# A change to a kernel

A Trainium2 kernel in raw Bass. Each change is traced through the code before it is run; then its result is given, and at the end why.

## The inputs

From the reference program:

~~~python
D_MODEL = 1024
BATCH = 1
SEQ = 2048
DEPTH = 1
CTX_LEN = 256
GRID_W = 64
D_MIX = D_MODEL
CHUNK = 128
EPS = 1e-6
RET_HEADS = 4
RET_WIDTH = D_MIX // 2
RET_DK = RET_WIDTH // RET_HEADS
RET_DV = RET_WIDTH // RET_HEADS
ROPE_BASE = 10000.0
SSD_WIDTH = D_MIX - RET_WIDTH
SSD_HEADDIM = 64
SSD_HEADS = SSD_WIDTH // SSD_HEADDIM
SSD_GROUPS = 2
SSD_HPG = SSD_HEADS // SSD_GROUPS
SSD_STATE = 128
SSD_CONV = 5
SSD_CONV_CH = SSD_WIDTH + 2 * SSD_GROUPS * SSD_STATE
D_PROJ = 4 * RET_WIDTH + SSD_WIDTH + SSD_CONV_CH + 2 * SSD_HEADS
MOE_GROUPS = 4
EXPERTS_PER_GROUP = 8
N_EXPERTS = MOE_GROUPS * EXPERTS_PER_GROUP
TOP_K = 2
D_EXPERT = D_MODEL // 2
MOE_BLOCK = 128
kernel_name = "hybrid_retention_ssd_hmoe_prefix_dit"
~~~

The reference program's inputs, by name, type and shape:

~~~text
x: float32 [1, 2048, 1024]
c: float32 [1, 1024]
ctx: float32 [1, 256, 1024]
c_ctx: float32 [1024]
w_mod: float32 [1, 1024, 6144]
b_mod: float32 [1, 6144]
norm_pre_mix: float32 [1, 1024]
norm_post_mix: float32 [1, 1024]
norm_pre_ffn: float32 [1, 1024]
norm_post_ffn: float32 [1, 1024]
w_in: float32 [1, 1024, 3600]
w_out: float32 [1, 1024, 1024]
ret_decay_f: float32 [1, 4]
ret_decay_b: float32 [1, 4]
ret_gn_w: float32 [1, 512]
ssd_conv_w: float32 [1, 5, 1024]
ssd_conv_b: float32 [1, 1024]
ssd_dt_bias_f: float32 [1, 8]
ssd_dt_bias_b: float32 [1, 8]
ssd_a_log_f: float32 [1, 8]
ssd_a_log_b: float32 [1, 8]
ssd_d: float32 [1, 8]
ssd_norm_w: float32 [1, 512]
moe_w_rg: float32 [1, 1024, 4]
moe_b_rg: float32 [1, 4]
moe_w_re: float32 [1, 4, 1024, 8]
moe_b_re: float32 [1, 4, 8]
moe_w_gate: float32 [1, 32, 1024, 512]
moe_w_up: float32 [1, 32, 1024, 512]
moe_w_down: float32 [1, 32, 512, 1024]
~~~

## The kernel

This version passes the check below. Parts that the changes do not touch are left out, as marked.

~~~python
import math
from contextlib import ExitStack
import numpy as np
import concourse.bass as bass
from concourse import mybir
F32 = mybir.dt.float32
I32 = mybir.dt.int32
F32R = mybir.dt.float32r
U32 = mybir.dt.uint32
ALU = mybir.AluOpType
ACT = mybir.ActivationFunctionType
AX = mybir.AxisListType.X
P = 128
D = 1024
KD = D // P
SEQ = 2048
CTX = 256
NT = (SEQ + CTX) // P
NCT = CTX // P
NL = SEQ // P
RH = 4
RW = 512
SH = 8
# ... lines 24 to 29 left out
NG = 4
EPG = 8
NE = 32
DE = 512
STRIDE = SEQ
SKIP = 1 << 20
IDS = 3
# ... lines 37 to 41 left out
    def __init__(self, sem, per=1, credit=0):
        self.sem, self.per, self.credit = sem, per, credit
    def at(self, turn, n=None):
        return turn * self.per + (self.credit + (self.per if n is None else n))
# ... lines 46 to 48 left out
    def sem(self, slot):
        return self.sems[slot]
    def at(self, use):
        return use * (16 * self.dmas) + (16 * self.dmas + self.credit)
# ... lines 53 to 60 left out
    def counter(self, name, per=1, credit=0):
        return Counter(self.semaphore(name), per, credit)
    def landing(self, name, slots=1, dmas=1, credit=0):
# ... lines 64 to 68 left out
    def sb(self, name, shape, dt=F32, stack=None, side="left"):
        return (stack or self.keep).enter_context(self.nc.sbuf_tensor(name, shape, dt, side=side))
    def at(self, name, shape, offset, dt=F32):
        return self.nc.alloc_sbuf_tensor_at(name, shape, dt, offset=offset)
    def places(self, offset):
        taken = [-(-offset // 32) * 32]
        def place(name, shape, dt=F32):
            here = taken[0]
            taken[0] += -(-4 * math.prod(shape[1:]) // 32) * 32
            return self.at(name, shape, here, dt)
# ... lines 79 to 91 left out
        "ident": kit.sb("ident", [P, P]),
# ... lines 93 to 108 left out
        "tri": kit.sb("tri", [P, 5, P], side="right"),
        "wn": kit.sb("wn", [P, KD], side="right"),
        "dcol": kit.sb("skip_by_channel", [P, 8], side="right"),
        "slots": kit.sb("slots", [P, 2, NL], I32, side="right"),
# ... lines 113 to 118 left out
        "mod": kit.sb("mod", [P, 4, D]),
# ... lines 120 to 123 left out
def tile_of(dram, t, lo=None, hi=None):
# ... lines 125 to 131 left out
def front(nc, kit, io, g, dram):
    NGR = NT // 2
    LAST_TURN = NGR - 1
    NB = 6
# ... lines 136 to 153 left out
    FREED = {"ch0": 1, "ch1": 3, "z": 5}
# ... lines 155 to 171 left out
    with ExitStack() as st:
        wh, wl = g["w_high"], g["w_low"]
# ... lines 174 to 190 left out
        place = kit.places(nc.sbuf_top)
# ... lines 192 to 196 left out
        place = kit.places(rope_at)
        both = place("c_both", [P, KD, P])
        ones = place("ones", [P, 1])
        place = kit.places(g["w_high_at"] - 3 * KD * 512 * 4)
        msums = place("mod_sums", [P, 2, 2, 2 * P])
        rows = place("mod_rows", [P, len(MODS), 512])
        place = kit.places(g["w_high_at"])
# ... lines 204 to 206 left out
        bias = place("dt_bias", [P, 2, SH])
# ... lines 208 to 212 left out
        place = kit.places(g["w_low_at"])
# ... lines 214 to 216 left out
        place = kit.places(under)
# ... lines 218 to 239 left out
        summed = kit.counter("mod_columns_summed")
# ... lines 241 to 262 left out
        wls = kit.counter("w_low_ready")
# ... lines 264 to 281 left out
        part = kit.counter("mod_part_sum")
# ... lines 283 to 366 left out
            sp.dma_start(g["ident"][:, :], io["ident"]).then_inc(ident_in.sem(0), 16)
# ... lines 368 to 470 left out
                    sp.dma_start(dram["mod"][:, n * D:(n + 1) * D], mrow[:]).then_inc(mod_out.sem(0), 16)
# ... lines 472 to 485 left out
            nc.gpsimd.tensor_tensor(halves[:], g["ident"][0:32, 0:16], g["ident"][0:32, 16:32], ALU.add).then_inc(halved.sem, 1)
# ... lines 487 to 494 left out
        def _(act):
# ... lines 496 to 502 left out
            def modulate(t, j):
# ... lines 504 to 510 left out
                for k in range(KD):
                    m = nc.scalar.activation(hraw[:, k], xT[:, k], ACT.Identity,
                                             bias=g["cols"][:, 0, k, c:c + 1], scale=g["cols"][:, 1, k, c:c + 1])
# ... lines 514 to 540 left out
            def modulate_half(half):
                act.wait_ge(cols.sem, cols.at(half))
                for k in range(4 * half, 4 * half + 4):
                    m = nc.scalar.activation(hraw[:, k], xT[:, k], ACT.Identity,
                                             bias=g["cols"][:, 0, k, 1:2], scale=g["cols"][:, 1, k, 1:2])
# ... lines 546 to 584 left out
            first, second, third = (pieces_of(c) for c in FREED)
# ... lines 586 to 655 left out
        def _(pe):
            ident = g["ident"][:, :]
# ... lines 658 to 676 left out
            def products(p, s, o):
                c, j = OUTS[p][o]
                bank = acc[:, o % NB]
                if c in LAST:
                    pe.wait_ge(wls.sem, LAST[c])
                else:
                    pe.wait_ge(fls.sem, SPLIT_FIRST[c])
                if c[:2] == "ch":
                    for b in range(2):
                        w = slice((2 * j + b) * P, (2 * j + b + 1) * P)
                        for k in range(KD):
                            for n, (a, h) in enumerate(((wh, hh), (wh, hl), (wl, hh))):
                                m = nc.tensor.matmul(bank[:, b * 2 * P:(b + 1) * 2 * P], a[:, PLACE[c], k, w], h[:, s, k], start=(k == 0 and n == 0), stop=(k == KD - 1 and n == 2))
                    return m
                if c == "dt":
                    for k in range(KD):
                        for n, h in enumerate((hh, hl)):
                            m = nc.tensor.matmul(bank[0:32, 0:2 * P], wdt[:, k], h[:, s, k], start=(k == 0 and n == 0), stop=(k == KD - 1 and n == 1))
                    return m
                span = slice(j * P, (j + 1) * P)
                for k in range(KD):
                    for n, (h, high_) in enumerate(((hh, True), (hh, False), (hl, True))):
                        m = nc.tensor.matmul(bank, h[:, s, k, span], (wh if high_ else wl)[:, PLACE[c], k], start=(k == 0 and n == 0), stop=(k == KD - 1 and n == 2))
                return m
            def turn_rows(bank, lo, hi):
                nc.tensor.transpose(acc[:, bank, 0:hi - lo], crow[lo:hi, :], g["ident"][lo:hi, lo:hi]).then_inc(c_turned.sem, 1)
# ... lines 703 to 712 left out
                    m = nc.tensor.matmul(acc[:, SUMS + i // 2, at:at + 2], rows[:, i, b * P:(b + 1) * P], g["ident"][:, 0:65:64], start=True, stop=True)
# ... lines 714 to 765 left out
                        m = nc.tensor.matmul(two[:, d, n * NS:(n + 1) * NS], g["tri"][:, tri], da[:, d].rearrange("p t h -> p (t h)"), start=True, stop=True)
# ... lines 767 to 774 left out
                    m = nc.tensor.matmul(two[0:1, half], g["tri"][:, 4, 0:1], macc[:, n % 2, half * 512:(half + 1) * 512], start=True, stop=True)
# ... lines 776 to 789 left out
        def _(dve):
# ... lines 791 to 804 left out
            products = [0]
# ... lines 806 to 832 left out
            def row_sums(n):
                i = BY_DVE[n]
                for k in range(KD):
                    if k % 4 == 0:
                        dve.wait_ge(wm_in.sem(2 * i + k // 4), wm_in.at(0))
                    for c in range(2):
                        part, scale, to = wm[i][:, k, 2 * P:4 * P], g["csil"][:, c, k:k + 1], msums[:, n, c]
# ... lines 840 to 907 left out
            first, second, third = (pieces_of(c) for c in FREED)
# ... lines 909 to 918 left out
            def part_sum(m):
                n, k = m // KD, m % KD
                dve.wait_ge(slab_in.sem(m % 2), slab_in.at(m // 2))
                to, scale = macc[:, n % 2], g["csil"][:, 0, k:k + 1]
# ... lines 923 to 949 left out
            def step(ins):
# ... lines 951 to 983 left out
            def weights():
                dve.wait_ge(tabs.sem, 2)
                for d in range(2):
                    w = g["E"][:, :, 3 * d + 1, :]
                    m = V.tensor_tensor(w, w, dt_dt[:, :, d], ALU.mult)
                m.then_inc(tabs.sem, 1)
# ... lines 990 to 1022 left out
def states(nc, kit, io, g, dram):
    TURNS = NT + NCT
    with ExitStack() as st:
# ... lines 1026 to 1030 left out
        sb = kit.sb("s_sb", [P, 2, 2, 512], stack=st)
# ... lines 1032 to 1057 left out
        def _(sp):
# ... lines 1059 to 1067 left out
        def _(pool):
# ... lines 1069 to 1082 left out
        def _(pe):
# ... lines 1084 to 1089 left out
                    m = nc.tensor.transpose(xT[:, s, c * P:(c + 1) * P], uc[:, ring[1], c], g["ident"][:, :])
# ... lines 1091 to 1093 left out
                    m = nc.tensor.transpose(bT[:, s, c * P:(c + 1) * P], uc[:, ring[1], 4 + c], g["ident"][:, :])
# ... lines 1095 to 1106 left out
        def _(act):
# ... lines 1108 to 1114 left out
                    act.dma_start(tile_of(dram["sb"], tile), state[:, s].rearrange("p a b -> p (a b)")).then_inc(s_out.sem(s), 16)
# ... lines 1116 to 1119 left out
        def _(dve):
# ... lines 1121 to 1139 left out
def mixing(nc, kit, io, g, dram):
    with ExitStack() as st:
# ... lines 1142 to 1145 left out
        sb = kit.sb("m_sb", [P, 2, 2, 512], stack=st)
# ... lines 1147 to 1167 left out
        bank = kit.ps("m_bank", [P, 8, 512], st)
# ... lines 1169 to 1180 left out
        prod = kit.counter("m_products", 3, credit=3)
# ... lines 1182 to 1207 left out
        zeroed = kit.counter("m_zeroed")
# ... lines 1209 to 1217 left out
        def there(t):
            return not isinstance(t, int) or 0 <= t < NL
# ... lines 1220 to 1222 left out
        def _(sp):
# ... lines 1224 to 1239 left out
                sp.dma_start(sb[:, s].rearrange("p a b -> p (a b)"), tile_of(dram["sb"], tile)).then_inc(sb_in.sem(s), 16)
# ... lines 1241 to 1248 left out
            sp.dma_start(g["mod"][:].rearrange("p a b -> p (a b)"), dram["mod"].to_broadcast([P, 4 * D])).then_inc(mod_in.sem(0), 16)
# ... lines 1250 to 1268 left out
        def _(pool):
# ... lines 1270 to 1274 left out
                nc.gpsimd.tensor_tensor(by(dav[:, d], SH), g["tri"][:, 2 * d].unsqueeze(1).to_broadcast([P, SH, P]),
                                        heads(tile_row(g["dd"], t + NCT, 2 + d), P), ALU.mult).then_inc(davs.sem, 1)
# ... lines 1277 to 1303 left out
        def _(pe):
            for x in (turned, prod, yret, yssd, upr, ups):
                pe.sem_inc(x.sem, x.credit)
            ident = g["ident"][:, :]
# ... lines 1308 to 1375 left out
                            m = nc.tensor.matmul(bank[:, 5 + half], g["tri"][:, 1 + 2 * d], dav[:, d, half * 512:(half + 1) * 512], start=(d == 0), stop=(d == 1))
# ... lines 1377 to 1379 left out
        def _(act):
            for x in (left, exps, ssq, yrs, yssdn):
                act.sem_inc(x.sem, x.credit)
            def steps(t):
                act.wait_ge(gate.sem, gate.at(t - 1))
                for h in range(SH):
                    m = nc.scalar.activation(G[:, h], g["tri"][:, 0], ACT.Identity,
                                             scale=g["dd"][:, bass.ds(t + NCT, 1), 0, h:h + 1].rearrange("p a b -> p (a b)"),
                                             bias=g["dd"][:, bass.ds(t + NCT, 1), 1, h:h + 1].rearrange("p a b -> p (a b)"))
                m.then_inc(spreads.sem, 1)
            def body(t, use, s):
# ... lines 1391 to 1411 left out
                if there(t):
                    act.wait_ge(ssd_gated.sem, ssd_gated.at(t))
                    nc.scalar.activation(sq[:], t1[:], ACT.Square, accum_out=rs[:, 4:5]).then_inc(ssq.sem, 1)
                if there(t + 1):
                    act.wait_ge(prod.sem, prod.at(t + 1))
                    nc.scalar.activation(L[:].rearrange("p h n -> p (h n)"), bank[:, 5:7].rearrange("p a b -> p (a b)"), ACT.Exp).then_inc(exps.sem, 1)
                if there(t):
                    act.wait_ge(rstd.sem, rstd.at(t, 2))
                    act.wait_ge(y_out.sem(s), y_out.at(use - 1))
                    nc.scalar.activation(yc[:, s, 512:D], t1[:], ACT.Copy, scale=rs[:, 5:6]).then_inc(yssdn.sem, 1)
# ... lines 1422 to 1424 left out
                    if s:
                        act.wait_ge(w_out_in.sem(0), w_out_in.at(0))
                        act.wait_ge(wn_whole.sem, wn_whole.at(0))
                        row = g["w_out"][:, bass.ds(use, 1), :].rearrange("p o f -> p (o f)")
                        nc.scalar.activation(row, row, ACT.Copy, scale=g["wn"][:, bass.ds(use, 1)]).then_inc(w_scaled.sem, 1)
# ... lines 1430 to 1433 left out
        def _(dve):
# ... lines 1435 to 1439 left out
            for c in range(4):
                nc.vector.tensor_scalar(skip[:, c], g["ident"][:, :], g["dcol"][:, c:c + 1], None, ALU.mult).then_inc(skips.sem, 1)
            def body(t, use, s):
                if there(t):
                    tile = t + NCT
                    dve.wait_ge(spreads.sem, spreads.at(t))
                    dve.wait_ge(prod.sem, prod.at(t, 2))
                    nc.vector.tensor_tensor(G[:].rearrange("p (c r) n -> p c r n", c=SG), G[:].rearrange("p (c r) n -> p c r n", c=SG),
                                            bank[:, 7, 0:SG * P].rearrange("p (c n) -> p c n", c=SG).unsqueeze(2).to_broadcast([P, SG, SH // SG, P]), ALU.mult).then_inc(gate.sem, 1)
# ... lines 1449 to 1458 left out
                    nc.vector.tensor_tensor(g["sf"][:, 1 - s, 0], sd[:, 0], bank[:, 4], ALU.add).then_inc(news.sem, 1)
# ... lines 1460 to 1467 left out
                if there(t):
# ... lines 1469 to 1476 left out
                    nc.vector.tensor_tensor(g["sf"][:, 1 - s, 1], sd[:, 1], bank[:, 7], ALU.add).then_inc(news.sem, 1)
                    dve.wait_ge(ysum.sem, ysum.at(t, 2))
                    nc.vector.tensor_tensor(t3[:], t3[:], t2[:], ALU.add).then_inc(ysum.sem, 1)
                    dve.wait_ge(yssd.sem, yssd.at(t, 2))
                    dve.wait_ge(ysum.sem, ysum.at(t, 3))
                    nc.vector.tensor_tensor(t3[:], t3[:], bank[:, 1], ALU.add).then_inc(ysum.sem, 1)
                if there(t + 1):
# ... lines 1484 to 1487 left out
                    dve.wait_ge(prod.sem, prod.at(t + 1, 1))
                    nc.vector.tensor_tensor(sT[:], bank[:, 4], g["DT"][:].rearrange("p h n -> p (h n)"), ALU.mult).then_inc(sTs.sem, 1)
            turns(dve, body)
def residual(nc, kit, io, g, dram):
    with ExitStack() as st:
        w = g["w_out"]
        kit.fill("r_fill_first", 2048, st)
        wh = kit.sb("r_w_high", [P, KD, D], F32R, stack=st)
        wl = kit.sb("r_w_low", [P, KD, D], F32R, stack=st)
        wr = kit.sb("r_wr", [P, KD, NG + NE], stack=st)
        br = kit.sb("r_br", [P, NG + NE], stack=st)
        y, x = g["r_y"], g["r_x"]
        kit.fill("r_fill", 512, st)
        yT = kit.sb("r_yT", [P, 2, 2, KD, P], F32R, stack=st)
        hT = kit.sb("r_hT", [P, 2, KD, P], stack=st)
# ... lines 1503 to 1506 left out
        h2 = kit.sb("r_h2", [P, 2, D], stack=st)
        pT = kit.ps("r_pT", [P, KD, P], st)
        py = kit.ps("r_py", [P, 2, 2, 512], st)
# ... lines 1510 to 1516 stand in the diff
        spare = kit.sb("o_one_up", [P, P], stack=st)
        l8 = kit.sb("o_l8", [P, 2, EPG], stack=st)
# ... lines 1519 to 1560 stand in the diff
        x1_out = kit.landing("r_x1_out", 2, credit=16)
        h2_out = kit.landing("r_h2_out", 2, credit=16)
        whs = kit.counter("r_w_high_ready")
        wls = kit.counter("r_w_low_ready")
        yTt = kit.counter("r_y_transposed")
        yTh = kit.counter("r_yT_high_ready")
        yTl = kit.counter("r_yT_low_ready")
        prod = kit.counter("r_product")
# ... lines 1569 to 1574 left out
        yns = kit.counter("r_y_normed")
        x1s = kit.counter("r_x1_ready")
        h2m = kit.counter("r_h2_scaled")
        h2s = kit.counter("r_h2_ready")
        hTt = kit.counter("r_h_transposed", credit=1)
        hTs = kit.counter("r_hT_ready")
        lgp = kit.counter("r_logits_product", credit=1)
# ... lines 1582 to 1588 stand in the diff
        @block.sync
        def _(sp):
            for s in range(2):
# ... lines 1592 to 1601 left out
            sp.dma_start(iota[:], io["iota8"]).then_inc(o_in.sem(0), 16)
            sp.dma_start(row[:], io["tokens"]).then_inc(o_in.sem(0), 16)
            one = w_l.sem(0)
            sp.dma_start(wr[:, :, 0:NG], io["moe_w_rg"].rearrange("o (k p) n -> p (o k) n", p=P)).then_inc(one, 16)
            for n in range(NG):
                sp.dma_start(wr[:, :, NG + n * EPG:NG + (n + 1) * EPG], io["moe_w_re"][0, n].rearrange("(k p) e -> p k e", p=P)).then_inc(one, 16)
            sp.dma_start(br[:, 0:NG], io["moe_b_rg"].to_broadcast([P, NG])).then_inc(one, 16)
            sp.dma_start(br[:, NG:NG + NE], io["moe_b_re"].rearrange("o g e -> o (g e)").to_broadcast([P, NE])).then_inc(one, 16)
            for t in range(2, NL):
# ... lines 1611 to 1614 left out
                if 3 <= t < 9:
                    if t == 3:
                        sp.wait_ge(wls.sem, wls.at(KD - 1))
                    third, n = divmod(t - 3, 2)
                    load_sixth(sp, io, g["e_raw"], 0, third, n, g["e_w_in"].sem(third))
        @block.gpsimd
        def _(pool):
            nc.gpsimd.memset(none[:, :, 0], SKIP).then_inc(zeroed.sem, 1)
# ... lines 1623 to 1629 stand in the diff
            pool.wait_ge(spared.sem, spared.at(0))
            for part in dram["ids"].rearrange("(q p n) o -> q p (n o)", q=4, p=P):
# ... lines 1632 to 1657 stand in the diff
        def _(pe):
# ... lines 1659 to 1664 stand in the diff
                    if there(t - 2):
                        pe.wait_ge(hTs.sem, hTs.at(t - 2))
                    elif there(t):
                        pe.wait_ge(yTl.sem, yTl.at(t))
                    for k in range(KD):
# ... lines 1670 to 1686 stand in the diff
                        pe.wait_ge(yTl.sem, yTl.at(t + 1))
                    else:
                        pe.wait_ge(hTs.sem, hTs.at(t - 2))
# ... lines 1690 to 1717 stand in the diff
                    nc.scalar.activation(sq[:], x1[:, 1 - s], ACT.Square, accum_out=ss[:, 1:2]).then_inc(ssq_x.sem, 1)
                    act.dma_start(tile_of(dram["x1"], t - 1), x1[:, 1 - s]).then_inc(x1_out.sem(1 - s), 16)
                if there(t + 1):
                    act.wait_ge(yTt.sem, yTt.at(t + 1))
                    if there(t - 1):
                        act.wait_ge(prod.sem, prod.at(t - 1))
                    nc.scalar.activation(yT[:, 1 - s, 0], pT[:], ACT.Copy).then_inc(yTh.sem, 1)
# ... lines 1725 to 1730 stand in the diff
                        act.wait_ge(ssq_x.sem, ssq_x.at(t - 1))
                        act.wait_ge(yns.sem, yns.at(t - 1))
                    nc.scalar.activation(sq[:], py[:, s].rearrange("p a b -> p (a b)"), ACT.Square, accum_out=ss[:, 0:1]).then_inc(ssq_y.sem, 1)
                if there(t - 1):
                    act.wait_ge(hTt.sem, hTt.at(t - 1))
# ... lines 1736 to 1748 stand in the diff
                act.wait_ge(h2_out.sem(s), h2_out.at(NL // 2 - 1))
        @block.vector
        def _(dve):
            dve.sem_inc(lgs.sem, lgs.credit)
            V = nc.vector
            done = [0]
            def link(ins):
                done[0] += 1
                ins.then_inc(step.sem, 1)
                dve.wait_ge(step.sem, done[0])
            def choose_group(r):
                s = r % 2
# ... lines 1761 to 1767 stand in the diff
                V.tensor_tensor(l8[:, s, 0:NG], pl[:, 0:NG], br[:, 0:NG], ALU.add).then_inc(lgs.sem, 1)
                V.tensor_tensor(le[:].rearrange("p a b -> p (a b)"), pl[:, NG:NG + NE], br[:, NG:NG + NE], ALU.add).then_inc(lgs.sem, 1)
# ... lines 1770 to 1777 stand in the diff
                s = r % 2
# ... lines 1779 to 1813 stand in the diff
                    dve.wait_ge(yTh.sem, yTh.at(t + 1))
                    nc.vector.tensor_tensor(yT[:, 1 - s, 1], pT[:], yT[:, 1 - s, 0].bitcast(F32), ALU.subtract).then_inc(yTl.sem, 1)
                if isinstance(t, int) and t == -1:
                    for k in range(KD):
                        dve.wait_ge(whs.sem, whs.at(k))
                        nc.vector.tensor_tensor(wl[:, k], w[:, k], wh[:, k].bitcast(F32), ALU.subtract).then_inc(wls.sem, 1)
                if there(t - 1):
                    dve.wait_ge(rstd_x.sem, rstd_x.at(t - 1))
                    dve.wait_ge(h2_out.sem(1 - s), h2_out.at(use + (s - 2)))
                    dve.wait_ge(hTt.sem, hTt.at(t - 3)) if there(t - 3) else None
# ... lines 1824 to 1829 stand in the diff
                        dve.wait_ge(x1s.sem, x1s.at(t - 1))
                    nc.vector.scalar_tensor_tensor(out=yn[:], in0=py[:, s].rearrange("p a b -> p (a b)"), scalar=ss[:, 2:3], in1=g["mod"][:, 0], op0=ALU.mult, op1=ALU.mult).then_inc(yns.sem, 1)
                    dve.wait_ge(yns.sem, yns.at(t))
                    dve.wait_ge(x_in.sem(s), x_in.at(use))
                    dve.wait_ge(x1_out.sem(s), x1_out.at(use - 1))
# ... lines 1835 to 1849 stand in the diff
    src = ("moe_w_gate", "moe_w_up")[n]
    if third < 2:
        to = raw[:, third].rearrange("p (k n f) -> p k n f", k=KD, n=2)[:, :, n]
        eng.dma_start(to, io[src][0, bass.ds(e, 1), :, third * 256:(third + 1) * 256].rearrange("o (k p) f -> p (o k) f", p=P)).then_inc(landed, 16)
    else:
        to = raw[:, third, n * THIRD // 2:(n + 1) * THIRD // 2].rearrange("p (k f) -> p k f", k=2)
        eng.dma_start(to, io["moe_w_down"][0, bass.ds(e, 1), n * 256:(n + 1) * 256].rearrange("o (k p) f -> p (o k) f", p=P)).then_inc(landed, 16)
# ... lines 1857 to 1859 left out
def experts(nc, kit, io, g, dram):
    MAXB = NL
    HALF = THIRD // 2
    with ExitStack() as st:
        raw = g["e_raw"]
        kit.fill("e_fill_first", 2048, st)
        wh = kit.sb("e_w_high", [P, 3, THIRD], F32R, stack=st)
        wl = kit.sb("e_w_low", [P, 3, THIRD], F32R, stack=st)
        ids = kit.sb("e_ids", [P, IDS], I32, stack=st)
# ... lines 1869 to 1874 left out
        hT = kit.sb("e_hT", [P, 2, DE // P, P], F32R, stack=st)
# ... lines 1876 to 1888 left out
        wls = kit.counter("e_w_low_ready", 6, credit=6)
# ... lines 1890 to 1896 left out
        hTs = kit.counter("e_hT_high_ready", 2, credit=2)
# ... lines 1898 to 1904 left out
        def over_blocks(eng, body, enter=None):
# ... lines 1906 to 1909 left out
            def one(following):
                body(eng.snap(count, min_val=0, max_val=2 * NE), eng.snap(at, min_val=0, max_val=NE * STRIDE - P), following)
                eng.reg_add(count, count, 1)
                eng.reg_add(at, at, P)
            def expert(e, following):
                blocks = eng.value_load(g["blocks"][0:1, bass.ds(e, 1)], min_val=1, max_val=MAXB)
                eng.reg_mov(at, e * STRIDE)
                if enter:
                    enter(e)
                if following is None:
# ... lines 1920 to 1927 left out
            with eng.Fori(0, NE - 1) as e:
                expert(e, e + 1)
            expert(NE - 1, None)
            return count
        @block.sync
        def _(sp):
            def load(e):
                for third in range(3):
                    sp.wait_ge(wls.sem, wls.at(e - 1, 2 * third + 2))
                    load_third(sp, io, raw, e, third, w_in.sem(third))
            sp.wait_ge(x_in.sem(0), x_in.at(0))
            with sp.Fori(1, NE // 4) as e:
# ... lines 1940 to 1942 left out
            with sp.Fori(NE // 4, NE) as e:
# ... lines 1944 to 1950 left out
        def _(pool):
# ... lines 1952 to 1965 left out
            def scatter(b):
                pool.wait_ge(held_on.sem, held_on.at(b))
                pool.sem_inc(junk.sem, 1)
                pool.wait_ge(ya.sem, ya.at(b - 3))
                pool.wait_ge(yd.sem, yd.at(b - 3))
                pool.wait_ge(none.sem, none.at(0))
                pool.sem_inc(junk.sem, 1)
                pool.indirect_dma_start(dram["ys"], bass.IndirectOffsetOnAxis(ap=held[:, 0, 1:2], axis=0), y[:], None, compute_op=ALU.add).then_inc(y_out.sem(0), 16)
# ... lines 1974 to 1981 left out
                pool.dma_start(ids[:], dram["ids"][bass.ds(row, P), :]).then_inc(ids_in.sem(0), 16)
# ... lines 1983 to 2009 left out
        def _(pe):
            for x_ in (xTt, prodG, hTt, prodY):
                pe.sem_inc(x_.sem, x_.credit)
            ident = g["ident"][:, :]
# ... lines 2014 to 2068 left out
                nc.tensor.matmul(pG[:, 0], ident, g["mod"][:, 0, 0:512], start=True, stop=True)
# ... lines 2070 to 2072 left out
        def _(act):
# ... lines 2074 to 2079 left out
            def high(e, third):
                act.wait_ge(w_in.sem(third), w_in.at(e))
                for n in range(2):
                    part = slice(n * HALF, (n + 1) * HALF)
# ... lines 2084 to 2109 left out
        def _(dve):
# ... lines 2111 to 2119 left out
            def low(e, third):
                for n in range(2):
                    part = slice(n * HALF, (n + 1) * HALF)
# ... lines 2123 to 2156 left out
def combine(nc, kit, io, g, dram):
    GROUP = 2
    with ExitStack() as st:
# ... lines 2160 to 2171 left out
        def _(sp):
# ... lines 2173 to 2179 left out
        def _(act):
# ... lines 2181 to 2186 left out
        def _(pool):
# ... lines 2188 to 2192 left out
        def _(dve):
            def gain(t):
                dve.wait_ge(ssq.sem, ssq.at(t))
                nc.vector.tensor_tensor(yy[:, t], yy[:, t], g["mod"][:, 3], ALU.mult).then_inc(gained.sem, 1)
# ... lines 2197 to 2204 left out
def program(nc, io):
    kit = Kit(nc)
    g = globals_of(kit)
    def scratch(name, shape):
        return nc.dram_tensor(name, shape, F32).ap()
    dram = {
# ... lines 2211 to 2220 left out
        "ids": nc.dram_tensor("tokens_sorted", (NE * STRIDE, IDS), I32).ap(),
# ... lines 2222 to 2224 left out
    for part in ("w_high", "w_low"):
# ... lines 2226 to 2291 left out
~~~

## The check

Each version is built for the chip and then run in the instruction-level simulator with its race detector on. The run must end, and the outputs must be finite and agree with the reference within bounds. A version can fail by a data race, a semaphore race, a deadlock, NaN or inf, wrong values, a read of memory that it has not written, or a refusal by the build. The simulator fills memory that was never written with NaN and refuses most reads of bytes that still belong to an earlier tile. The race detector takes semaphore waits and drains, with what follows from them, as order. Queue order serves between TensorE's matmuls and transposes, except in the row-tile case below; on another engine it does not order a compute instruction's write after an earlier compute instruction's read, whatever the distance. It also counts as data races, when nothing orders them, two engines on one PSUM bank and 32-partition quadrant, reads included; two matmuls from different row tiles of one tiling mode into one bank and quadrant; and two Pool instructions in which different Q7 cores both read or both write the same 16 partitions, the cores being counted from each operand's start partition. A wait on an engine's compute instruction covers its earlier compute instructions. Most reads of SBUF or PSUM bytes last written under another tensor's name are refused, padding included.

## Change 1, to the kernel above

~~~diff
--- before.py
+++ after.py
@@ -1510,7 +1510,7 @@
         pl = kit.ps("r_pl", [P, 512], st)
         pr = kit.ps("r_pr", [P, 512], st)
         iota = kit.sb("o_iota", [P, EPG], stack=st)
-        first = kit.sb("o_first_slot", [P, NE], stack=st)
+        number = kit.sb("o_expert_number", [P, NE], stack=st)
         row = kit.sb("o_row", [P, NL], I32, stack=st)
         token = kit.sb("o_token", [P, NL, 2, IDS], I32, stack=st)
         none = kit.sb("o_none", [P, NE * STRIDE // P // 4, IDS], I32, stack=st)
@@ -1519,42 +1519,39 @@
         le = kit.sb("o_le", [P, NG, EPG], stack=st)
         m8 = kit.sb("o_m8", [P, EPG], stack=st)
         i8 = kit.sb("o_i8", [P, EPG], U32, stack=st)
-        fg = kit.sb("o_fg", [P, 1], stack=st)
+        fg8 = kit.sb("o_group_first", [P, 1], stack=st)
         og = kit.sb("o_og", [P, NG], stack=st)
         w32 = kit.sb("o_w32", [P, NG, EPG], stack=st)
         s8 = kit.sb("o_s8", [P, EPG], stack=st)
         v8 = kit.sb("o_v8", [P, 2, EPG], stack=st)
         j8 = kit.sb("o_j8", [P, EPG], U32, stack=st)
-        fe = kit.sb("o_fe", [P, 2], stack=st)
-        o8 = kit.sb("o_o8", [P, 2, EPG], stack=st)
+        gl = kit.sb("o_two_experts", [P, 2], stack=st)
         oh = kit.sb("o_oh", [P, 2, 2, NE], stack=st)
         both = kit.sb("o_both", [P, 2, NE], stack=st)
-        summed = kit.sb("o_summed", [P, NE], stack=st)
+        summed = kit.sb("o_summed", [P, 3, NE], stack=st)
         d4 = kit.sb("o_d4", [P, 2, NG], stack=st)
         e4 = kit.sb("o_e4", [P, 2, NG], stack=st)
         den = kit.sb("o_den", [P, 2, 1], stack=st)
         ex = kit.sb("o_ex", [P, 2, 1], stack=st)
         dn = kit.sb("o_dn", [P, 1], stack=st)
-        rank = kit.sb("o_rank", [P, NE], stack=st)
         wr2 = kit.sb("o_wr2", [P, 2, NE], stack=st)
         sl = kit.sb("o_sl", [P, 2], stack=st)
+        nf = kit.sb("o_counts", [1, NE], stack=st)
         nb = kit.sb("o_nb", [1, NE], I32, stack=st)
         o_in = kit.landing("o_const_in", dmas=2)
         spare_in = kit.landing("o_spare_in")
-        ruled = kit.counter("o_const_ready", 9)
+        ruled = kit.counter("o_const_ready", 10)
         ids_init = kit.landing("o_ids_init", dmas=4)
         ids_out = kit.landing("o_ids_out", dmas=2)
         zeroed = kit.counter("o_zeroed", 5)
         spared = kit.counter("o_spare_rows_set")
         step = kit.counter("o_step")
+        chosen = kit.counter("o_chosen")
+        ranks_read = kit.counter("o_ranks_read")
+        placed = kit.counter("o_placed")
         asked = kit.counter("o_exp_done", 2)
         ranked = kit.counter("o_ranked")
         counted = kit.counter("o_counted")
-        NA, NB, RANK_READ = 15, 8, 5
-        def chosen_at(r, k):
-            return r * NA + max(r - 1, 0) * NB + k
-        def placed_at(r, k):
-            return min(r + 2, NL) * NA + r * NB + k
         w_l = kit.landing("r_w_in", dmas=NG + 3)
         y_in = kit.landing("r_y_in", 2)
         x_in = kit.landing("r_x_in", 2)
@@ -1582,7 +1579,7 @@
         lgs = kit.counter("r_logits_ready", 2, credit=2)
         block = st.enter_context(nc.Block())
         def turns(eng, body):
-            for t in range(-1, NL + 4):
+            for t in range(-1, NL + 1):
                 body(t, t // 2, t % 2)
         def there(t):
             return 0 <= t < NL
@@ -1623,7 +1620,7 @@
             nc.gpsimd.memset(none[:, :, 2], 0).then_inc(zeroed.sem, 1)
             for s in range(2):
                 nc.gpsimd.memset(l8[:, s], -3.0e38).then_inc(zeroed.sem, 1)
-            nc.gpsimd.memset(summed[:], 0.0).then_inc(zeroed.sem, 1)
+            nc.gpsimd.memset(summed[:, 0], 0.0).then_inc(zeroed.sem, 1)
             pool.wait_ge(zeroed.sem, zeroed.at(0))
             pool.wait_ge(spare_in.sem(0), spare_in.at(0))
             nc.gpsimd.tensor_scalar(none[:, :, 1], spare[:], float(SEQ - 1), None, ALU.add).then_inc(spared.sem, 1)
@@ -1632,26 +1629,34 @@
                 pool.dma_start(part, none[:].rearrange("p n o -> p (n o)")).then_inc(ids_init.sem(0), 16)
             pool.wait_ge(o_in.sem(0), o_in.at(0))
             for n in range(NG):
-                nc.gpsimd.tensor_scalar(first[:, n * EPG:(n + 1) * EPG], iota[:], float(STRIDE), float(n * EPG * STRIDE), ALU.mult, ALU.add).then_inc(ruled.sem, 1)
+                nc.gpsimd.tensor_scalar(number[:, n * EPG:(n + 1) * EPG], iota[:], float(n * EPG), None, ALU.add).then_inc(ruled.sem, 1)
+            pool.wait_ge(ruled.sem, ruled.at(0, NG))
+            nc.gpsimd.tensor_scalar(summed[0:1, 0], number[0:1, :], float(STRIDE), None, ALU.mult).then_inc(ruled.sem, 1)
             nc.gpsimd.tensor_scalar(g["spare"][:], row[:, 0:1], SEQ, None, ALU.add).then_inc(ruled.sem, 1)
             for k in range(2):
                 nc.gpsimd.tensor_scalar(token[:, :, k, 0], row[:], 0, None, ALU.add).then_inc(ruled.sem, 1)
                 nc.gpsimd.tensor_scalar(token[:, :, k, 1], row[:], 0, None, ALU.add).then_inc(ruled.sem, 1)
+            def scatter(r):
+                if r == 0:
+                    pool.wait_ge(ids_init.sem(0), ids_init.at(0))
+                    pool.wait_ge(ruled.sem, ruled.at(0))
+                pool.wait_ge(placed.sem, placed.at(r))
+                for k in range(2):
+                    pool.indirect_dma_start(dram["ids"], bass.IndirectOffsetOnAxis(ap=g["slots"][:, k, r:r + 1], axis=0), token[:, r, k], None).then_inc(ids_out.sem(0), 16)
             def body(t, use, s):
                 if there(t - 1):
                     pool.wait_ge(ssq_x.sem, ssq_x.at(t - 1))
                     rstd_root(nc, g, pool, eps_x, t - 1, 1, ss[:, 3:4], ss[:, 1:2], D).then_inc(rstd_x.sem, 1)
-                if there(t - 4):
-                    r = t - 4
-                    if r == 0:
-                        pool.wait_ge(ids_init.sem(0), ids_init.at(0))
-                        pool.wait_ge(ruled.sem, ruled.at(0))
-                    pool.wait_ge(step.sem, placed_at(r, NB))
-                    for k in range(2):
-                        pool.indirect_dma_start(dram["ids"], bass.IndirectOffsetOnAxis(ap=g["slots"][:, k, r:r + 1], axis=0), token[:, r, k], None).then_inc(ids_out.sem(0), 16)
+                if there(t - 4) and t < NL:
+                    scatter(t - 4)
                 if there(t):
                     pool.wait_ge(ssq_y.sem, ssq_y.at(t))
                     rstd_root(nc, g, pool, eps_y, t, 1, ss[:, 2:3], ss[:, 0:1], D).then_inc(rstd_y.sem, 1)
+                if t == NL - 1:
+                    scatter(NL - 4)
+                if t == NL:
+                    for r in range(NL - 3, NL):
+                        scatter(r)
             turns(pool, body)
             pool.wait_ge(ids_out.sem(0), ids_out.at(NL - 1))
         @block.tensor
@@ -1659,6 +1664,43 @@
             for x_ in (hTt, lgp):
                 pe.sem_inc(x_.sem, x_.credit)
             ident = g["ident"][:, :]
+            def products(t, s):
+                if there(t - 2):
+                    pe.wait_ge(yns.sem, yns.at(t - 2))
+                pe.wait_ge(yTh.sem, yTh.at(t))
+                pe.wait_ge(yTl.sem, yTl.at(t))
+                for k in range(KD):
+                    if t == NL - 1 and k == KD - 2:
+                        ranks(t - 3)
+                    pe.wait_ge(wls.sem, wls.at(k))
+                    for part, with_ in ((0, wh), (0, wl), (1, wh)):
+                        for n in range(2):
+                            m = nc.tensor.matmul(py[:, s, n], yT[:, s, part, k], with_[:, k, n * 512:(n + 1) * 512], start=(k == 0 and part == 0 and with_ is wh),
+                                                 stop=(k == KD - 1 and part == 1))
+                m.then_inc(prod.sem, 1)
+            def logits(r):
+                pe.wait_ge(w_l.sem(0), w_l.at(0))
+                pe.wait_ge(hTs.sem, hTs.at(r))
+                pe.wait_ge(lgs.sem, lgs.at(r - 1))
+                for k in range(KD):
+                    m = nc.tensor.matmul(pl[:, 0:NG + NE], hT[:, r % 2, k], wr[:, k], start=(k == 0), stop=(k == KD - 1))
+                m.then_inc(lgp.sem, 1)
+            def ranks(r):
+                pe.wait_ge(chosen.sem, chosen.at(r))
+                if r:
+                    pe.wait_ge(ranks_read.sem, ranks_read.at(r - 1))
+                else:
+                    pe.wait_ge(zeroed.sem, zeroed.at(0))
+                    pe.wait_ge(ruled.sem, ruled.at(0))
+                nc.tensor.matmul(pr[:, 0:NE], g["tri"][:, 3], both[:, r % 2], start=True, stop=False)
+                nc.tensor.matmul(pr[:, 0:NE], g["tri"][:, 4], summed[:, r % 3], start=False, stop=True).then_inc(ranked.sem, 1)
+                if r == NL - 1:
+                    nc.tensor.matmul(pr[:, NE:2 * NE], g["tri"][:, 4], both[:, r % 2], start=True, stop=False)
+                    nc.tensor.matmul(pr[:, NE:2 * NE], g["tri"][:, 4], summed[:, r % 3], start=False, stop=True).then_inc(counted.sem, 1)
+            def keep_busy(n):
+                pe.wait_ge(yns.sem, yns.at(NL - 2))
+                for _ in range(n):
+                    nc.tensor.matmul(py[:, NL % 2, 0], ident, g["mod"][:, 0, 0:512], start=True, stop=True)
             def body(t, use, s):
                 if there(t + 1):
                     pe.wait_ge(y_in.sem(1 - s), y_in.at(use + s))
@@ -1670,17 +1712,7 @@
                         m = nc.tensor.transpose(pT[:, k], y[:, 1 - s, k * P:(k + 1) * P], ident)
                     m.then_inc(yTt.sem, 1)
                 if there(t):
-                    if there(t - 2):
-                        pe.wait_ge(yns.sem, yns.at(t - 2))
-                    pe.wait_ge(yTh.sem, yTh.at(t))
-                    pe.wait_ge(yTl.sem, yTl.at(t))
-                    for k in range(KD):
-                        pe.wait_ge(wls.sem, wls.at(k))
-                        for part, with_ in ((0, wh), (0, wl), (1, wh)):
-                            for n in range(2):
-                                m = nc.tensor.matmul(py[:, s, n], yT[:, s, part, k], with_[:, k, n * 512:(n + 1) * 512], start=(k == 0 and part == 0 and with_ is wh),
-                                                     stop=(k == KD - 1 and part == 1))
-                    m.then_inc(prod.sem, 1)
+                    products(t, s)
                 if there(t - 1):
                     pe.wait_ge(h2s.sem, h2s.at(t - 1))
                     if there(t + 1):
@@ -1690,28 +1722,28 @@
                     for k in range(KD):
                         m = nc.tensor.transpose(pT[:, k], h2[:, 1 - s, k * P:(k + 1) * P], ident)
                     m.then_inc(hTt.sem, 1)
-                if there(t - 2):
-                    pe.wait_ge(w_l.sem(0), w_l.at(0))
-                    pe.wait_ge(hTs.sem, hTs.at(t - 2))
-                    pe.wait_ge(lgs.sem, lgs.at(t - 3))
-                    for k in range(KD):
-                        m = nc.tensor.matmul(pl[:, 0:NG + NE], hT[:, s, k], wr[:, k], start=(k == 0), stop=(k == KD - 1))
-                    m.then_inc(lgp.sem, 1)
-                if there(t - 3):
-                    r = t - 3
-                    pe.wait_ge(step.sem, chosen_at(r, NA))
-                    if r:
-                        pe.wait_ge(step.sem, placed_at(r - 1, RANK_READ))
-                    else:
-                        pe.wait_ge(zeroed.sem, zeroed.at(0))
-                    nc.tensor.matmul(pr[:, 0:NE], g["tri"][:, 3], both[:, r % 2], start=True, stop=False)
-                    nc.tensor.matmul(pr[:, 0:NE], g["tri"][:, 4], summed[:], start=False, stop=True).then_inc(ranked.sem, 1)
-                    if r == NL - 1:
-                        nc.tensor.matmul(pr[:, NE:2 * NE], g["tri"][:, 4], both[:, r % 2], start=True, stop=False)
-                        nc.tensor.matmul(pr[:, NE:2 * NE], g["tri"][:, 4], summed[:], start=False, stop=True).then_inc(counted.sem, 1)
+                if there(t - 2) and t < NL:
+                    logits(t - 2)
+                if there(t - 3) and t < NL - 1:
+                    ranks(t - 3)
+                if t == NL - 1:
+                    keep_busy(3)
+                    logits(NL - 2)
+                    keep_busy(1)
+                if t == NL:
+                    ranks(NL - 3)
+                    logits(NL - 1)
+                    ranks(NL - 2)
+                    ranks(NL - 1)
             turns(pe, body)
         @block.scalar
         def _(act):
+            def weights(r):
+                act.wait_ge(chosen.sem, chosen.at(r))
+                if r >= 2:
+                    act.wait_ge(placed.sem, placed.at(r - 2))
+                nc.scalar.activation(e4[:, r % 2], d4[:, r % 2], ACT.Exp, accum_out=den[:, r % 2]).then_inc(asked.sem, 1)
+                nc.scalar.activation(ex[:, r % 2], v8[:, r % 2, 0:1], ACT.Exp, bias=v8[:, r % 2, 1:2], scale=-1.0).then_inc(asked.sem, 1)
             def body(t, use, s):
                 if there(t - 1):
                     act.wait_ge(x1s.sem, x1s.at(t - 1))
@@ -1725,6 +1757,8 @@
                 if isinstance(t, int) and t == -1:
                     for k in range(KD):
                         nc.scalar.activation(wh[:, k], w[:, k], ACT.Copy).then_inc(whs.sem, 1)
+                if t == NL - 1:
+                    weights(t - 3)
                 if there(t):
                     act.wait_ge(prod.sem, prod.at(t))
                     if there(t - 1):
@@ -1736,13 +1770,11 @@
                     act.wait_ge(lgp.sem, lgp.at(t - 3)) if there(t - 3) else None
                     nc.scalar.activation(hT[:, 1 - s], pT[:], ACT.Copy).then_inc(hTs.sem, 1)
                     act.dma_start(tile_of(dram["h2"].rearrange("(t p) d -> t p d", p=P), t - 1), h2[:, 1 - s]).then_inc(h2_out.sem(1 - s), 16)
-                if there(t - 3):
-                    r = t - 3
-                    act.wait_ge(step.sem, chosen_at(r, NA))
-                    if r >= 2:
-                        act.wait_ge(step.sem, placed_at(r - 2, NB))
-                    nc.scalar.activation(e4[:, r % 2], d4[:, r % 2], ACT.Exp, accum_out=den[:, r % 2]).then_inc(asked.sem, 1)
-                    nc.scalar.activation(ex[:, r % 2], v8[:, r % 2, 0:1], ACT.Exp, bias=v8[:, r % 2, 1:2], scale=-1.0).then_inc(asked.sem, 1)
+                if there(t - 3) and t < NL - 1:
+                    weights(t - 3)
+                if t == NL:
+                    for r in range(NL - 3, NL):
+                        weights(r)
             turns(act, body)
             for s in range(2):
                 act.wait_ge(x1_out.sem(s), x1_out.at(NL // 2 - 1))
@@ -1761,7 +1793,7 @@
                 dve.wait_ge(lgp.sem, lgp.at(r))
                 if r == 0:
                     dve.wait_ge(zeroed.sem, zeroed.at(0))
-                    dve.wait_ge(o_in.sem(0), o_in.at(0))
+                    dve.wait_ge(ruled.sem, ruled.at(0))
                     dve.wait_ge(w_l.sem(0), w_l.at(0))
                 if r >= 2:
                     dve.wait_ge(asked.sem, asked.at(r - 2))
@@ -1770,8 +1802,8 @@
                 dve.wait_ge(lgs.sem, lgs.at(r))
                 link(V.max(m8[:], l8[:, s]))
                 link(V.max_index(i8[:], m8[:], l8[:, s]))
-                link(V.tensor_copy(fg[:], i8[:, 0:1]))
-                link(V.tensor_scalar(og[:], iota[:, 0:NG], fg[:, 0:1], None, ALU.is_equal))
+                link(V.tensor_scalar(fg8[:], i8[:, 0:1], float(EPG), None, ALU.mult))
+                link(V.tensor_scalar(og[:], number[:].rearrange("p (g e) -> p g e", g=NG)[:, :, 0], fg8[:, 0:1], None, ALU.is_equal))
                 link(V.tensor_scalar(d4[:, s], l8[:, s, 0:NG], m8[:, 0:1], None, ALU.subtract))
                 link(V.tensor_tensor(w32[:], le[:], og[:].unsqueeze(2).to_broadcast([P, NG, EPG]), ALU.mult))
             def choose_experts(r):
@@ -1779,35 +1811,34 @@
                 link(V.tensor_reduce(s8[:], w32[:].rearrange("p g e -> p e g"), AX, ALU.add))
                 link(V.max(v8[:, s], s8[:]))
                 link(V.max_index(j8[:], v8[:, s], s8[:]))
-                link(V.tensor_copy(fe[:], j8[:, 0:2]))
-                for k in range(2):
-                    link(V.tensor_scalar(o8[:, k], iota[:], fe[:, k:k + 1], None, ALU.is_equal))
-                for k in range(2):
-                    link(V.tensor_tensor(oh[:, s, k].rearrange("p (g e) -> p g e", g=NG), og[:].unsqueeze(2).to_broadcast([P, NG, EPG]),
-                                         o8[:, k].unsqueeze(1).to_broadcast([P, NG, EPG]), ALU.mult))
-                link(V.tensor_tensor(both[:, s], oh[:, s, 0], oh[:, s, 1], ALU.add))
+                link(V.tensor_scalar(gl[:], j8[:, 0:2], fg8[:, 0:1], None, ALU.add))
+                link(V.tensor_tensor(oh[:, s], gl[:].unsqueeze(2).to_broadcast([P, 2, NE]), number[:].unsqueeze(1).to_broadcast([P, 2, NE]), ALU.is_equal))
+                if r >= 2:
+                    dve.wait_ge(ranked.sem, ranked.at(r - 2))
+                V.tensor_tensor(both[:, s], oh[:, s, 0], oh[:, s, 1], ALU.add).then_inc(chosen.sem, 1)
+                if r < NL - 1:
+                    dve.wait_ge(chosen.sem, chosen.at(r))
+                    link(V.tensor_tensor(summed[:, (r + 1) % 3], summed[:, r % 3], both[:, s], ALU.add))
             def choose(r):
                 choose_group(r)
                 choose_experts(r)
             def place(r):
                 s = r % 2
-                if r == 0:
-                    dve.wait_ge(ruled.sem, ruled.at(0))
                 dve.wait_ge(asked.sem, asked.at(r))
                 link(V.scalar_tensor_tensor(out=dn[:], in0=ex[:, s], scalar=1.0, in1=den[:, s], op0=ALU.add, op1=ALU.mult))
                 w0, w1 = (token[:, r, k, 2:3].bitcast(F32) for k in range(2))
                 link(V.reciprocal(w0, dn[:]))
                 link(V.tensor_tensor(w1, w0, ex[:, s], ALU.mult))
                 dve.wait_ge(ranked.sem, ranked.at(r))
+                V.tensor_tensor(wr2[:], oh[:, s], pr[:, 0:NE].unsqueeze(1).to_broadcast([P, 2, NE]), ALU.mult).then_inc(ranks_read.sem, 1)
+                dve.wait_ge(ranks_read.sem, ranks_read.at(r))
+                link(V.tensor_reduce(sl[:], wr2[:], AX, ALU.add))
+                V.tensor_copy(g["slots"][:, :, r], sl[:]).then_inc(placed.sem, 1)
+                dve.wait_ge(placed.sem, placed.at(r))
                 if r == NL - 1:
                     dve.wait_ge(counted.sem, counted.at(0))
-                link(V.tensor_tensor(summed[:], summed[:], both[:, s], ALU.add))
-                link(V.tensor_tensor(rank[:], pr[:, 0:NE], first[:], ALU.add))
-                link(V.tensor_tensor(wr2[:], oh[:, s], rank[:].unsqueeze(1).to_broadcast([P, 2, NE]), ALU.mult))
-                link(V.tensor_reduce(sl[:], wr2[:], AX, ALU.add))
-                link(V.tensor_copy(g["slots"][:, :, r], sl[:]))
-                if r == NL - 1:
-                    link(V.tensor_scalar(nb[:], pr[0:1, NE:2 * NE], 1.0, float(P - 1), ALU.max, ALU.add))
+                    link(V.scalar_tensor_tensor(out=nf[:], in0=number[0:1, :], scalar=-float(STRIDE), in1=pr[0:1, NE:2 * NE], op0=ALU.mult, op1=ALU.add))
+                    link(V.tensor_scalar(nb[:], nf[:], 1.0, float(P - 1), ALU.max, ALU.add))
                     link(V.tensor_single_scalar(g["blocks"][:], nb[:], 7, ALU.arith_shift_right))
             def body(t, use, s):
                 if there(t + 1):
@@ -1824,6 +1855,8 @@
                     nc.vector.scalar_tensor_tensor(out=h2[:, 1 - s], in0=x1[:, 1 - s], scalar=ss[:, 3:4], in1=g["mod"][:, 2], op0=ALU.mult, op1=ALU.mult).then_inc(h2m.sem, 1)
                     dve.wait_ge(h2m.sem, h2m.at(t - 1))
                     nc.vector.tensor_tensor(h2[:, 1 - s], h2[:, 1 - s], g["mod"][:, 1], ALU.add).then_inc(h2s.sem, 1)
+                if t == NL - 1:
+                    place(t - 3)
                 if there(t):
                     dve.wait_ge(rstd_y.sem, rstd_y.at(t))
                     if there(t - 1):
@@ -1835,15 +1868,21 @@
                     if there(t - 2):
                         dve.wait_ge(h2m.sem, h2m.at(t - 2))
                     nc.vector.tensor_tensor(x1[:, s], yn[:], x[:, s], ALU.add).then_inc(x1s.sem, 1)
+                if there(t - 2) and t < NL - 1:
+                    choose(t - 2)
+                if there(t - 3) and t < NL - 1:
+                    place(t - 3)
                 if t == NL - 1:
-                    choose_group(t - 2)
+                    choose_group(NL - 3)
                 if t == NL:
-                    choose_experts(t - 3)
-                    place(t - 4)
-                if there(t - 2) and t != NL - 1:
-                    choose(t - 2)
-                if there(t - 3) and t != NL - 1:
-                    place(t - 3)
+                    choose_experts(NL - 3)
+                    choose_group(NL - 2)
+                    place(NL - 3)
+                    choose_experts(NL - 2)
+                    choose_group(NL - 1)
+                    place(NL - 2)
+                    choose_experts(NL - 1)
+                    place(NL - 1)
             turns(dve, body)
 THIRD = KD * DE
 def load_sixth(eng, io, raw, e, third, n, landed):
~~~

### Trace

1. The diff, hunk by hunk.
 - Tiles: `first` becomes `number`, `fg`/`fe`/`o8`/`rank` go, and `fg8`, `gl`, `nf` arrive. `summed` grows to [P, 3, NE]. `ruled` counts 10. New counters are `chosen`, `ranks_read` and `placed`.
 - `turns` ends at t = NL instead of NL + 3.
 - Pool: the memset covers only `summed[:, 0]`. `number` is built, then `summed[0:1, 0]` is seeded. Scatters are rescheduled.
 - PE: `products`, `logits` and `ranks` are split out, and `keep_busy` is new. `ranks(12)` sits inside the product of turn 15. The tail runs in turn 16.
 - ACT: `weights(r)` is rescheduled.
 - DVE: `choose_group`, `choose_experts` and `place` are rewritten, `counted` is awaited later, and the tail order is new.

2. Pool constants. `zeroed` gets 2 from `none`, 2 from `l8` and 1 from `summed[:, 0]`, which is 5 and agrees. `ruled` gets 4 + 1 + 1 + 4 = 10 and agrees. `ruled.at(0, NG)` is 4, so all of `number` has landed before `summed[0:1, 0]` reads it. That write follows the memset through `zeroed.at(0)`. DVE waits for `ruled.at(0)` = 10 in `choose_group(0)`, and PE waits for both counters in `ranks(0)`. Every new constant is written under its own name before it is read.

3. Does the seed give the right numbers? The second matmul of a rank, with `tri[:, 4]`, adds over partitions. The contents of `tri` are left out, but the old code used the same column block for totals. Row 0 then contributes 2048 * e, once. The largest value is 31 * 2048 = 63488 plus a count, exact in fp32. `nf` subtracts STRIDE * number again. `fg8` = 8 * group, `gl` = 8 * group + local index, and comparing with `number` gives the one-hot rows. The values agree with the old scheme.

4. The ring of `summed`. `choose_experts(r)` writes `(r + 1) % 3`. For r = 2 that is slot 0, last read by PE in `ranks(0)`, and `dve.wait_ge(ranked.sem, ranked.at(0))` stands before it. For r = 14 the slot is 0, last read by `ranks(12)`, and the wait is `ranked.at(12)`. PE's `ranks(r)` reads slot r % 3, written in `choose_experts(r - 1)` and linked before `chosen` r was issued, so `chosen.at(r)` covers it. `both[:, s]` is protected by the same `ranked` wait. The ring closes.

5. Could the tail deadlock? In turn 15 DVE's `place(12)` needs `asked.at(12)`, from ACT's `weights(12)` standing before ACT's wait for `prod`. It also needs `ranked.at(12)`, issued at k = 6 of PE's product 15. `ranks(12)` needs `chosen` 13 and `ranks_read` 12, both incremented in DVE's turn 14. `logits(13)` comes first, then `choose_group(13)` raises `lgs`, then `logits(14)` can go.
 Turn 16 on PE is `ranks(13)`, `logits(15)`, `ranks(14)`, `ranks(15)`. DVE runs experts 13, group 14, place 13, experts 14, group 15, place 14, experts 15, place 15. `logits(15)` needs `lgs.at(14)` from group 14. `ranks(14)` needs experts 14 and place 13. Group 15 needs `logits(15)`, which precedes `ranks(14)`. ACT's `weights(13..15)` need `chosen` and `placed.at(r - 2)`. No cycle appears.

6. Scatters: t = 4..15 give r = 0..11, then 12 in turn 15, and 13, 14, 15 in turn 16. That is 16 scatters with 32 each, 512 = `ids_out.at(15)`. `placed.at(r)` follows the token weights and the slots on DVE.

7. `keep_busy` writes `py[:, 0, 0]` in turn 15. The readers of that bank, ACT's square and DVE's `yn` of t = 14, are finished at `yns.at(14)`, which is awaited, and product 15 uses `py[:, 1]`. `ranks(12)` within the open product group writes `pr`, another bank, so no accumulation bits are touched. `m` in `products` is not changed by it.

8. Operands: `nf` takes one SBUF input and one PSUM input at partition 0, and `wr2` likewise one of each. Both are legal on VectorE. `fg8` and `gl` read U32 and write fp32 with an fp32 scalar. Later overwrites of `fg8` (group 14) come after experts 13, which is linked.

9. The bank `pr`, ordinary trips. In `ranks(5)` PE waits for `ranks_read.at(4)` = 5, incremented by the instruction that reads `pr[:, 0:NE]` in `place(4)`. DVE's `place(5)` waits for `ranked.at(5)` = 6, and PE's next write there waits for `ranks_read` 6. One writer and one reader alternate.

10. The last trip, r = 15. PE issues two matmuls to `pr[:, 0:NE]`, the second with `then_inc(ranked.sem, 1)` (value 16). With no wait between, it issues two more to `pr[:, NE:2 * NE]`, the last incrementing `counted`. DVE in `place(15)` does `dve.wait_ge(ranked.sem, ranked.at(r))` and immediately `V.tensor_tensor(wr2[:], oh[:, s], pr[:, 0:NE]...)`. Is that read ordered against the `counted` matmuls? The only wait on them is `dve.wait_ge(counted.sem, counted.at(0))`, and it now stands after `wr2`, `sl` and `placed`. Before the change it stood ahead of the first read of `pr`. PE has no wait for `ranks_read.at(15)` either. Nothing orders the two in either direction.

11. Do they collide despite disjoint columns? `pr` is [P, 512] fp32, 2048 bytes, one bank. Columns 0..31 and 32..63 are in that bank, and both accesses span all four quadrants. The Trainium skill's PSUM page says any two engines on one bank and quadrant at once raise a collision, disjoint columns included. The check counts exactly this.

12. Weighing: steps 2 to 9 close. Step 10 is a missing order on every schedule, between PE's count matmuls and DVE's rank read in `place(15)`. No earlier fault is found, so the forecast is a data race on the PSUM bank of `pr` at the last tile.

Verdict before the run: it fails with a data race (chance of passing: 4 in 100).

### Result

The version failed with a data race.

~~~text
PsumBankConflict: PSUM bank conflict (core 0): DVE READ(r_pr) and the earlier PE WRITE(r_pr) both use PSUM bank 7, partitions 0-31, and nothing orders them: the earlier instruction is PE instruction #6476 and engine DVE is only synchronized with PE instructions through #6474.
Prior Instruction I-11673 :  PE Matmult out=[dt.float32@r_pr_set+32:[[512, 128], [1, 32]]] in=[dt.float32@o_summed_set:[[96, 128], [1, 32]], dt.float32@tri_set+512:[[640, 128], [1, 128]]] start_tensor_calc=False stop_tensor_calc=True tile_size=(128, 128) tile_position=(0, 0)  update:S[o_counted]++1
Current Instruction I-12964 : DVE TensorTensor wait:S[o_ranked]>=16 out=[dt.float32@o_wr2_set:[[64, 128], [1, 64]]] in=[dt.float32@o_oh_set+64:[[128, 128], [1, 64]], dt.float32@r_pr_set:[[512, 128], [0, 2], [1, 32]]] op=AluOpType.mult  update:S[o_ranks_read]++1
~~~

## Trying a fix

Step 10 found this: PE #6474 is the matmul raising `o_ranked` to 16, #6476 the one updating `o_counted`, and DVE's `wr2` read waits only for the former. The repair awaits `counted` before that first read of `pr`, which covers both count matmuls.

~~~diff
--- before.py
+++ after.py
@@ -1831,4 +1831,6 @@
                 link(V.tensor_tensor(w1, w0, ex[:, s], ALU.mult))
                 dve.wait_ge(ranked.sem, ranked.at(r))
+                if r == NL - 1:
+                    dve.wait_ge(counted.sem, counted.at(0))
                 V.tensor_tensor(wr2[:], oh[:, s], pr[:, 0:NE].unsqueeze(1).to_broadcast([P, 2, NE]), ALU.mult).then_inc(ranks_read.sem, 1)
                 dve.wait_ge(ranks_read.sem, ranks_read.at(r))
@@ -1837,5 +1839,4 @@
                 dve.wait_ge(placed.sem, placed.at(r))
                 if r == NL - 1:
-                    dve.wait_ge(counted.sem, counted.at(0))
                     link(V.scalar_tensor_tensor(out=nf[:], in0=number[0:1, :], scalar=-float(STRIDE), in1=pr[0:1, NE:2 * NE], op0=ALU.mult, op1=ALU.add))
                     link(V.tensor_scalar(nb[:], nf[:], 1.0, float(P - 1), ALU.max, ALU.add))
~~~

For r = 15 both reads of `pr` now follow all four matmuls of `ranks(15)`. The count matmuls wait for nothing that `place(15)` supplies, so the moved wait closes no cycle. No semaphore total and no tile size changes. Earlier ranks remain guarded by `ranks_read`. The remaining risk is a fault later in the run that the early stop hid, such as in the last scatters or in the block counts. Chance of passing: 91 in 100.

The patched version passed the check.

The pass confirms that awaiting `counted` before the `wr2` read cures the fault in the simulator; the patched version was not run on a chip. It gives up one overlap: `place(15)` can no longer read the ranks while the count matmuls run. The rest of the change stays. The order could also be supplied on PE, by a wait for `ranks_read.at(r)` before the count matmuls, which no run tested.

## Why change 1 failed

The deciding rule, that two engines on one bank and quadrant must be ordered even at disjoint columns, comes from the check. Before the change, the `counted` wait stood ahead of the first read of `pr`.

On a chip (not run) nothing in the failing version keeps the read and the matmuls apart. The PSUM page measured error 1004 and wrong read data for such overlaps.

The trace in hindsight. Step 10 decided it, by asking what orders the `wr2` read against the two count matmuls and finding only the moved wait. Step 11 supplied the bank size. Both hold.

Step 3 rested in part on the left-out contents of `tri`. The patched version keeps the seed, the three-slot ring, the tail order and `keep_busy`, and its pass bears out steps 3 to 7 as far as the check reaches. The trace named no second fault, and the patched run showed none.

To carry over. When a change moves a semaphore wait later, list every access, read or write, that the old position covered. Compare those in PSUM by bank and quadrant, not by column, with the accesses that the wait stands for, above all in a last trip that adds matmuls after the usual increment.
